# A change to a kernel

A Trainium2 kernel in raw Bass. Each change is traced through the code before it is run; then its result is given, and at the end why.

## The inputs

From the reference program:

~~~python
D_MODEL = 1024
BATCH = 1
SEQ = 1024
DEPTH = 1
HEAD_DIM = 64
ATTN_HEADS = 8
ATTN_KV_HEADS = 2
ATTN_GROUP = ATTN_HEADS // ATTN_KV_HEADS
WINDOW = 128
ATTN_WIDTH = ATTN_HEADS * HEAD_DIM
ATTN_KV_WIDTH = ATTN_KV_HEADS * HEAD_DIM
RET_HEADS = 4
RET_HEAD_DIM = 128
RET_WIDTH = RET_HEADS * RET_HEAD_DIM
RET_CHUNK = 128
PEER_HEADS = 8
PEER_N_KEYS = 128
PEER_N_EXPERTS = PEER_N_KEYS * PEER_N_KEYS
PEER_QUERY_DIM = 256
PEER_HALF_DIM = PEER_QUERY_DIM // 2
PEER_TOPK = 16
PEER_BLOCK = 128
DEEPNORM_ALPHA = (2 * DEPTH) ** 0.25
DEEPNORM_BETA = (8 * DEPTH) ** -0.25
LN_EPS = 1e-5
GN_EPS = 1e-5
IN_SPLITS = (ATTN_WIDTH, ATTN_KV_WIDTH, ATTN_KV_WIDTH, RET_WIDTH, RET_WIDTH, RET_WIDTH, RET_WIDTH, D_MODEL, D_MODEL)
IN_WIDTH = sum(IN_SPLITS)
V_COLUMN_GROUPS = (2, 5)
kernel_name = "hybrid_swa_retention_peer_deepnorm"
_drawn_inputs = setup_inputs
def setup_inputs(seed: int = 0) -> dict:
    key = jax.random.key(seed)
    ks = jax.random.split(key, 16)
    f32 = jnp.float32
    def normal(k, shape, scale):
        return jax.random.normal(k, shape, f32) * scale
    col_scale = np.concatenate([np.full((w,), DEEPNORM_BETA if i in V_COLUMN_GROUPS else 1.0, np.float32)
                                for i, w in enumerate(IN_SPLITS)])
    return {
        "x": normal(ks[0], (BATCH, SEQ, D_MODEL), 1.0),
        "w_in": normal(ks[1], (DEPTH, D_MODEL, IN_WIDTH), D_MODEL ** -0.5) * jnp.asarray(col_scale),
        "attn_sinks": normal(ks[2], (DEPTH, ATTN_HEADS), 0.5),
        "ret_gn_gain": 1.0 + normal(ks[3], (DEPTH, RET_WIDTH), 0.02),
        "w_attn_branch": normal(ks[4], (DEPTH, ATTN_WIDTH, D_MODEL), DEEPNORM_BETA * ATTN_WIDTH ** -0.5),
        "w_ret_branch": normal(ks[5], (DEPTH, RET_WIDTH, D_MODEL), DEEPNORM_BETA * RET_WIDTH ** -0.5),
        "w_out": normal(ks[6], (DEPTH, D_MODEL, D_MODEL), DEEPNORM_BETA * D_MODEL ** -0.5),
        "ln_mix_gain": 1.0 + normal(ks[7], (DEPTH, D_MODEL), 0.02),
        "ln_mix_bias": normal(ks[8], (DEPTH, D_MODEL), 0.02),
        "w_peer_query": normal(ks[9], (DEPTH, D_MODEL, PEER_HEADS * PEER_QUERY_DIM), D_MODEL ** -0.5),
        "peer_sub_keys": normal(ks[10], (DEPTH, 2, PEER_N_KEYS, PEER_HALF_DIM), PEER_HALF_DIM ** -0.5),
        "peer_down": normal(ks[11], (DEPTH, PEER_N_EXPERTS, D_MODEL), D_MODEL ** -0.5),
        "peer_up": normal(ks[12], (DEPTH, PEER_N_EXPERTS, D_MODEL), DEEPNORM_BETA),
        "ln_ffn_gain": 1.0 + normal(ks[13], (DEPTH, D_MODEL), 0.02),
        "ln_ffn_bias": normal(ks[14], (DEPTH, D_MODEL), 0.02),
    }
def setup_inputs(seed=0):
    import zlib
    import numpy as np
    out = dict(_drawn_inputs(seed))
    spreads = {}
    factors = {'attn_sinks': 4.683, 'ret_gn_gain': 5.16, 'ln_ffn_gain': 2.741, 'ln_ffn_bias': 2.873}
    for name, (base, spread) in spreads.items():
        noise = np.random.default_rng([zlib.crc32(name.encode()), seed]).standard_normal(out[name].shape)
        drawn = base * np.exp(spread * noise) if base else spread * noise
        out[name] = __import__('jax').numpy.asarray(drawn.astype(out[name].dtype))
    for name, factor in factors.items():
        out[name] = (out[name] * factor).astype(out[name].dtype)
    return out
~~~

## The kernel

This version passes the check below. Parts that the changes do not touch are left out, as marked.

~~~python
from contextlib import ExitStack
import concourse.bass as bass
import numpy as np
from concourse import mybir
F32 = mybir.dt.float32
U32 = mybir.dt.uint32
ALU = mybir.AluOpType
ACT = mybir.ActivationFunctionType
AX = mybir.AxisListType.X
P = 128
D = 1024
KD = D // P
S = 1024
TILES = 2
NT = TILES * P
BLOCKS = S // NT
HD, KVH, GROUP = 64, 2, 4
AH = KVH * GROUP
RH = 4
PH, TOPK, NK = 8, 16, 128
SLOTS = PH * TOPK
ALPHA = float(2.0 ** 0.25)
EPS = 1e-5
FAR = 1.0e30
LOWEST = -3.0e38
RING = 10
PAIR = 2
GROUPS = TILES * SLOTS // PAIR
TGROUPS = SLOTS // PAIR
_ROUNDS = -(-GROUPS // (RING // PAIR))
_SHORT = _ROUNDS * (RING // PAIR) - GROUPS
PLACE = [j for r in range(_ROUNDS) for j in range(RING // PAIR - ((r + 1) * _SHORT // _ROUNDS > r * _SHORT // _ROUNDS))]
WRING = 3
BANKS = 6
PICKS = ["rows", "columns", "softmax"]
PARTS = (
    [("kv",), ("qa", 0), ("qa", 1), ("scores", 0, 0), ("qr", 0), ("turn", 0, 0), ("scores", 0, 1),
     ("qr", 1), ("pv", 0, 0), ("turn", 0, 1), ("scores", 1, 0), ("kr", 0), ("pv", 0, 1), ("turn", 1, 0),
     ("scores", 1, 1), ("kr", 1), ("pv", 1, 0), ("turn", 1, 1), ("vr", 0), ("pv", 1, 1), ("vr", 1),
     ("gr", 0), ("ret_scores", 0), ("gr", 1), ("ret_out", 0), ("gate", 0), ("ret_turn", 0),
     ("ret_scores", 1), ("gate", 1), ("ret_out", 1), ("ret_turn", 1)]
    + [p for m in range(0, KD, 2)
       for p in ([("gate", m), ("gate", m + 1)] if m else []) + [("branch", m), ("branch", m + 1)]]
    + [("out", n) for n in range(4)] + [("norm", 0), ("x1turn", 0), ("norm", 1), ("x1turn", 1)]
    + [p for h in range(PH) for p in (("query", h), ("halves", h))]
    + [("pick", 0, s) for s in PICKS] + [("publish",)]
)
TAIL = tuple([("rank", h) for h in range(PH)] + [("pick", 1, s) for s in PICKS])
TAIL_EVERY = 2
TAIL_GROUPS = TAIL_EVERY * len(TAIL)
_LONG = ("halves", "kv", "qa", "qr", "kr", "vr", "gr", "gate", "out", "query", "scores", "ret_out", "norm")
EFFORT = np.cumsum([4 if p[0] in _LONG or p[0] == "pick" else 2 for p in PARTS]).tolist()
PAIRS = [p for p in PARTS if p[0] in ("kv", "qa", "qr", "kr", "vr", "gr", "gate", "out", "query")
         or (p[0] == "branch" and p[1] % 2 == 0)]
PAIR_AT = {p: n for n, p in enumerate(PAIRS)}
for _m in range(1, KD, 2):
    PAIR_AT[("branch", _m)] = PAIR_AT[("branch", _m - 1)]
USES = []
# ... lines 59 to 61 left out
USE_AT = {u: n for n, u in enumerate(USES)}
LAST_USE = [USE_AT[(p[0], p[1] + 1, 0) if p[0] == "branch" else (*p, 0)] for p in PAIRS]
BANK_USES = [len(range(b, len(USES), BANKS)) for b in range(BANKS)]
BUF_PAIRS = [len(range(b, len(PAIRS), WRING)) for b in range(WRING)]
C_IDENT, C_DIST, C_RMASK, C_QDEC, C_KDEC, C_IOTA, C_END = np.cumsum([0, P, 2 * P, RH * P, RH * P, RH, TOPK]).tolist()
R_MG, R_MB, R_FG, R_FB, R_GN, R_SINK, R_END = np.cumsum([0, D, D, D, D, RH * P, AH]).tolist()
def log_gammas():
    return np.log1p(-(2.0 ** (-5.0 - np.arange(RH, dtype=np.float32)))).astype(np.float32)
# ... lines 70 to 75 left out
    pos = np.arange(P, dtype=np.float32)
# ... lines 77 to 83 left out
def build(nc, xT_d, xn_d, w_d, keys_d, const_d, par_d, rows_d, out_d):
    slopes = [float(2.0 ** (-8.0 * (h + 1) / AH)) for h in range(AH)]
    chunk_decay = [float(np.exp(np.float32(P) * g)) for g in log_gammas()]
    with ExitStack() as ctx:
        def sb(name, shape, dt=F32):
            return ctx.enter_context(nc.sbuf_tensor(name, shape, dt))
        def sem(name):
            return ctx.enter_context(nc.semaphore(name))
        ps = ctx.enter_context(nc.psum_tensor("ps", [P, 8, 512], F32))
# ... lines 93 to 99 left out
        iota = const[:, C_IOTA:C_END]
# ... lines 101 to 103 left out
        rows = sb("rows", [P, RING, 2, D])
# ... lines 105 to 127 left out
        onehot = gates[:, :, :, :].rearrange("p a b n -> p (a b n)").rearrange("p (s a) -> p s a", a=TOPK)
# ... lines 129 to 138 left out
        idxf, posf = (qd[:, 2 * i:2 * i + 2, :] for i in range(2))
        part_e = ret[:, 0:2 * SLOTS].rearrange("p (a s) -> p a s", a=2)
        posu = ret[:, 2 * SLOTS:].bitcast(U32).rearrange("p (a s) -> p a s", a=2)
        topv = sb("topv", [P, PH, TOPK])
        topp = sb("topp", [P, SLOTS], U32)
# ... lines 144 to 149 left out
        hdot = sb("hdot", [P, 2, PAIR])
        hact = sb("hact", [P, 2, PAIR])
        diag = sb("diag", [P, 2, PAIR, P])
# ... lines 153 to 167 left out
        mix_step, fin_step = sem("mix_step"), sem("fin_step")
        published = sem("published")
        gathered = [sem(f"gathered{b}") for b in range(RING)]
        dots_done, gelu_done, diag_ready = sem("dots_done"), sem("gelu_done"), sem("diag_ready")
        up_done, acc_read = sem("up_done"), sem("acc_read")
# ... lines 173 to 175 left out
        def at(b, per, n):
            return b * per + n
        def started(b):
            return not isinstance(b, int) or b > 0
        def filled(b, *use):
            return at(b, len(USES), USE_AT[use] + 1)
        def bank_no(*use):
            return USE_AT[use] % BANKS
        def bank_of(*use):
            return ps[:, bank_no(*use), :]
        def free(b, *use):
            return at(b, BANK_USES[bank_no(*use)], USE_AT[use] // BANKS + 1)
        def stands(b, *uses):
            last = {bank_no(*u): u for u in sorted(uses, key=USE_AT.get)}
            return [(emptied[n], free(b, *u) + 1) for n, u in last.items()]
        def buffer(g, i):
            return PLACE[g] * PAIR + i
        def arrived(b, g):
            return at(b, 16 * PLACE.count(PLACE[g]), 16 * PLACE[:g + 1].count(PLACE[g]))
        def used_before(b, g):
            n = max([m for m in range(g) if PLACE[m] == PLACE[g]], default=None)
            if n is None:
                return at(b, GROUPS, max(m for m in range(GROUPS) if PLACE[m] == PLACE[g]) + 1 - GROUPS) if started(b) else None
            return at(b, GROUPS, n + 1)
        def settle(eng):
            eng.sem_inc(passed[eng is pool_engine], 1)
        def spread(g, mix, done):
            if g < TAIL_GROUPS:
                return
            share = EFFORT[-1] * (g - TAIL_GROUPS + 1) / (GROUPS - TAIL_GROUPS - 4)
            goal = sum(effort <= share for effort in EFFORT)
            while done[0] < goal:
                next(mix)
                done[0] += 1
        block = ctx.enter_context(nc.Block())
        @block.sync
        def _(sp):
            def loads(b):
                if started(b):
                    sp.wait_ge(bank_full, at(b, len(USES), 0))
                sp.dma_start(xT[:, :, :], xT_d[bass.ds(b, 1)].rearrange("b p k n -> (b p) k n")).then_inc(xT_landed, 16)
                for n, pair in enumerate(PAIRS):
                    if n >= WRING:
                        sp.wait_ge(bank_full, at(b, len(USES), LAST_USE[n - WRING] + 1))
                    elif started(b):
                        last = max(m for m in range(len(PAIRS)) if m % WRING == n)
                        sp.wait_ge(bank_full, at(b - 1, len(USES), LAST_USE[last] + 1))
                    sp.dma_start(weights[:, n % WRING].rearrange("p u k c -> p (u k c)"),
                                 w_d[n]).then_inc(landed[n % WRING], 16)
                    if isinstance(b, int) and n == 0:
                        sp.dma_start(const[:, :], const_d).then_inc(const_landed, 16)
                    if isinstance(b, int) and n == WRING - 1:
                        sp.dma_start(par[:, :], par_d).then_inc(par_landed, 16)
                        sp.dma_start(keys[:, :, :], keys_d).then_inc(keys_landed, 16)
                    if pair == ("gate", 5):
                        sp.wait_ge(bank_full, filled(b, "ret_turn", 1, 0))
                        sp.dma_start(x1n[:, :, :],
                                     xn_d[bass.ds(b, 1)].rearrange("b p t d -> (b p) t d")).then_inc(xn_landed, 16)
            loads(0)
            with sp.Fori(1, BLOCKS) as b:
                loads(b)
        @block.gpsimd
        def _(pool):
            def gathers(b):
                for g in range(GROUPS):
                    t, s0 = g // TGROUPS, (g % TGROUPS) * PAIR
                    if g % TGROUPS == 0:
                        pool.wait_ge(published, at(b, TILES, t + 1))
                    if used_before(b, g) is not None:
                        pool.wait_ge(up_done, used_before(b, g))
                        settle(pool)
                    for i in range(PAIR):
                        buf = buffer(g, i)
                        pool.indirect_dma_start(
                            out=rows[:, buf].rearrange("p a d -> p (a d)"), out_offset=None, in_=rows_d,
                            in_offset=bass.IndirectOffsetOnAxis(ap=expert[:, t, s0 + i:s0 + i + 1], axis=0),
                        ).then_inc(gathered[buf], 16)
            gathers(0)
            with pool.Fori(1, BLOCKS) as b:
                gathers(b)
        @block.scalar
        def _(act):
            def copy(out, use, b, scale=1.0, part=None):
                act.wait_ge(bank_full, filled(b, *use))
                bank = bank_of(*use)
                act.activation(out, bank if part is None else bank[part], ACT.Copy, scale=scale).then_inc(emptied[bank_no(*use)], 1)
            def mixer(b, parts=PARTS):
                for part in parts:
                    kind, *pos = part
                    if kind == "qa":
                        i = pos[0]
                        if i == 0 and started(b):
                            act.wait_ge(published, at(b, TILES, 0))
                        copy(qT[:, 2 * i:2 * i + 2, :].rearrange("p j n -> p (j n)"), (*part, 0), b, HD ** -0.5)
                    elif kind in ("qr", "kr"):
# ... lines 271 to 274 left out
                    elif kind == "scores":
                        c, h = pos
                        n = c * KVH + h
                        lo = P if isinstance(b, int) and b == 0 and c == 0 else 0
                        act.wait_ge(max_ready, at(b, 2 * KVH, n + 1))
                        for j in range(GROUP):
                            act.activation(probs[:, j, lo:], probs[:, j, lo:], ACT.Exp, bias=small[:, 4 + j:5 + j],
                                           accum_out=small[:, 12 + j:13 + j])
                        act.activation(small[:, 16:20], small[:, 8:12], ACT.Exp).then_inc(exp_done, 1)
                    elif kind == "turn":
                        c, h = pos
                        for k in range(2):
                            copy(probsT[:, k, :], (*part, k), b)
                    elif kind == "pv":
                        c, h = pos
                        half = slice(HD * h, HD * h + HD)
                        act.wait_ge(bank_full, filled(b, *part, 0))
                        bank = bank_of(*part, 0)
                        act.activation(attnT[half, :, c * P:c * P + P],
                                             bank[half].rearrange("p (j n) -> p j n", j=GROUP), ACT.Copy).then_inc(emptied[bank_no(*part, 0)], 1)
                    elif kind in ("gr", "gate"):
                        n = pos[0]
                        act.wait_ge(bank_full, filled(b, *part, 0))
                        bank = bank_of(*part, 0)
                        if kind == "gate":
                            for bank_emptied, turn in stands(b, ("branch", n - 2, 0) if n >= 2 else ("gr", n, 0)):
                                act.wait_ge(bank_emptied, turn)
                        elif started(b):
                            for bank_emptied, turn in stands(b - 1, ("branch", KD - 2 + n, 0)):
                                act.wait_ge(bank_emptied, turn)
                        ins = act.activation(gates[:, n % 2].rearrange("p a n -> p (a n)"), bank, ACT.Exp, scale=-1.0)
                        if kind == "gate":
# ... lines 307 to 309 left out
                    elif kind == "ret_turn":
                        c = pos[0]
                        act.wait_ge(bank_full, filled(b, *part, 0))
                        bank = bank_of(*part, 0)
                        act.activation(retT[:, :, c * P:c * P + P],
                                             bank.rearrange("p (h n) -> p h n", h=RH), ACT.Copy).then_inc(emptied[bank_no(*part, 0)], 1)
                    elif kind == "x1turn":
                        t = pos[0]
                        for i in range(2):
                            act.wait_ge(bank_full, filled(b, *part, i))
                            bank = bank_of(*part, i)
                            act.activation(xT[:, 4 * i:4 * i + 4, t * P:t * P + P],
                                                 bank.rearrange("p (k n) -> p k n", k=4), ACT.Copy).then_inc(emptied[bank_no(*part, i)], 1)
                    elif kind == "halves":
                        h = pos[0]
                        act.wait_ge(bank_full, filled(b, *part, 0))
                        bank = bank_of(*part, 0)
                        act.activation(kept[:, h].rearrange("p a n -> p (a n)"), bank[:, 2 * NK:], ACT.Copy).then_inc(scores_kept, 1)
                    elif kind == "query":
                        copy(queryT[:, :, :].rearrange("p a n -> p (a n)"), (*part, 0), b)
                    elif kind == "pick" and pos[1] == "softmax":
                        t = pos[0]
                        act.wait_ge(gdiff_ready, at(b, TILES, t + 1))
                        act.activation(topv[:, :, :], topv[:, :, :], ACT.Exp).then_inc(gexp_done, 1)
                    yield
            def peer(b, mix):
                done = [0]
                tail = mixer(b, TAIL)
                for g in range(GROUPS):
                    act.wait_ge(dots_done, at(b, GROUPS, g + 1))
                    if g > 1:
                        act.wait_ge(diag_ready, at(b, GROUPS, g - 1))
                    act.activation(hact[:, g % 2, :], hdot[:, g % 2, :], ACT.Gelu).then_inc(gelu_done, 1)
                    if g < TAIL_GROUPS and g % TAIL_EVERY == 0:
                        next(tail)
                    if mix:
                        spread(g, mix, done)
                    if g == TGROUPS + 12:
                        store(b, 0)
                store(b, 1)
            def store(b, t):
                act.wait_ge(out_ready, at(b, TILES, t + 1))
                act.dma_start(out_d[bass.ds(b, 1), t].rearrange("b p d -> (b p) d"), y[:, :]).then_inc(stored, 16)
            act.sem_inc(stored, 16)
            for _ in mixer(0):
                pass
            with act.Fori(0, BLOCKS - 1) as b:
                peer(b, mixer(b + 1))
            peer(BLOCKS - 1, None)
            act.wait_ge(stored, 16 * (TILES * BLOCKS + 1))
        @block.tensor
        def _(pe):
            def mixer(b, parts=PARTS):
                for part in parts:
                    kind, *pos = part
# ... lines 365 to 518 left out
                                                 queryT[:, half, t * P:t * P + P], keys[:, half, :],
                                                 start=True, stop=True)
                        last.then_inc(bank_full, 1)
                    yield
            def up(b, g):
                t, s0 = g // TGROUPS, (g % TGROUPS) * PAIR
                if g == TGROUPS:
                    pe.wait_ge(acc_read, at(b, TILES, 1))
                pe.wait_ge(diag_ready, at(b, GROUPS, g + 1))
                for i in range(PAIR):
                    buf = buffer(g, i)
                    for n in range(2):
                        last = pe.matmul(acc[:, n * 512:n * 512 + 512], diag[:, g % 2, i, :],
                                         rows[:, buf, 1, n * 512:n * 512 + 512],
                                         start=s0 + i == 0, stop=s0 + i == SLOTS - 1, skip_group_check=True)
                last.then_inc(up_done, 1)
            def peer(b, mix):
                done = [0]
                for g in range(GROUPS):
                    if mix:
                        spread(g, mix, done)
                    if g:
                        up(b, g - 1)
                up(b, GROUPS - 1)
            for _ in mixer(0):
                pass
            with pe.Fori(0, BLOCKS - 1) as b:
                peer(b, mixer(b + 1))
            peer(BLOCKS - 1, None)
        @block.vector
        def _(dve):
            def mixer(b, parts=PARTS):
                chain = 0 if parts is PARTS else MIX_STEPS
                def count():
                    nonlocal chain
                    chain += 1
                    return at(b, MIX_STEPS + TAIL_STEPS, chain)
                def top16(vals, ids, src, scratch):
                    dve.max(vals[:, 0:8], src).then_inc(mix_step, 1)
                    dve.wait_ge(mix_step, count())
                    settle(dve)
                    dve.max_index(ids[:, 0:8], vals[:, 0:8], src)
                    dve.match_replace(scratch, vals[:, 0:8], src, LOWEST).then_inc(mix_step, 1)
                    dve.wait_ge(mix_step, count())
                    settle(dve)
                    dve.max(vals[:, 8:16], scratch).then_inc(mix_step, 1)
                    dve.wait_ge(mix_step, count())
                    settle(dve)
                    return dve.max_index(ids[:, 8:16], vals[:, 8:16], scratch)
                def combine(t, h):
                    sums = cand[:, h % 2, :]
                    dve.tensor_tensor(sums.rearrange("p (i j) -> p i j", i=TOPK),
                                      val[:, t, 0, h].unsqueeze(2).to_broadcast([P, TOPK, TOPK]),
                                      val[:, t, 1, h].unsqueeze(1).to_broadcast([P, TOPK, TOPK]), ALU.add).then_inc(mix_step, 1)
                    dve.wait_ge(mix_step, count())
                    settle(dve)
                    top16(topv[:, h, :], topp[:, h * TOPK:(h + 1) * TOPK], sums, rest[:, 0, :]).then_inc(mix_step, 1)
                    dve.wait_ge(mix_step, count())
                    settle(dve)
                for part in parts:
# ... lines 579 to 588 left out
                    elif kind == "scores":
# ... lines 590 to 602 left out
                        for bank_emptied, turn in stands(b, (*part, 0), (*part, 1)):
                            dve.wait_ge(bank_emptied, turn)
                        dve.tensor_reduce(small[:, 0:4], probs[:, :, lo:], AX, ALU.max).then_inc(mix_step, 1)
                        dve.wait_ge(mix_step, count())
                        sinks = par[:, R_SINK + h * GROUP:R_SINK + (h + 1) * GROUP]
                        dve.tensor_tensor(small[:, 0:4], small[:, 0:4], sinks, ALU.max).then_inc(mix_step, 1)
                        dve.wait_ge(mix_step, count())
                        dve.tensor_scalar(small[:, 4:8], small[:, 0:4], -1.0, None, ALU.mult)
                        dve.tensor_tensor(small[:, 8:12], sinks, small[:, 0:4], ALU.subtract).then_inc(max_ready, 1)
                        dve.wait_ge(exp_done, at(b, 2 * KVH, c * KVH + h + 1))
                        dve.tensor_tensor(small[:, 20:24], small[:, 12:16], small[:, 16:20], ALU.add).then_inc(mix_step, 1)
                        dve.wait_ge(mix_step, count())
                        dve.reciprocal(small[:, 24:28], small[:, 20:24]).then_inc(mix_step, 1)
# ... lines 616 to 626 left out
                    elif kind == "gr":
# ... lines 628 to 631 left out
                        dve.wait_ge(swish_exp, at(b, 2, i + 1))
                        dve.tensor_scalar(e, e, 1.0, None, ALU.add).then_inc(mix_step, 1)
                        dve.wait_ge(mix_step, count())
                        dve.reciprocal(e, e).then_inc(mix_step, 1)
# ... lines 636 to 652 left out
                    elif kind == "ret_scores":
# ... lines 654 to 662 left out
                        for bank_emptied, turn in stands(b, ("qr", 0, 0), ("qr", 1, 0)):
                            dve.wait_ge(bank_emptied, turn)
                        dve.tensor_tensor(qd[:, :, :], qrT[:, :, c * P:c * P + P], qdec, ALU.mult).then_inc(qd_ready, 1)
                    elif kind == "ret_out":
                        c = pos[0]
# ... lines 668 to 685 left out
                        for bank_emptied, turn in stands(b, (*part, 0), ("gr", 0, 0), ("gr", 1, 0)):
                            dve.wait_ge(bank_emptied, turn)
                        dve.tensor_tensor(ret[:, :], ret[:, :], swish[:, c, :], ALU.mult).then_inc(ret_ready, 1)
                        dve.wait_ge(bank_full, filled(b, *part, 1))
                        bank = bank_of(*part, 1)
# ... lines 691 to 695 left out
                    elif kind == "branch":
# ... lines 697 to 699 left out
                        g = gates[:, m % 2].rearrange("p a n -> p (a n)")
                        dve.tensor_tensor(g, g, bank, ALU.mult).then_inc(mix_step, 1)
                        dve.wait_ge(mix_step, count())
                        ins = dve.tensor_tensor(merged[:, m, :], g[:, 0:NT], g[:, NT:], ALU.add)
                        ins.then_inc(emptied[bank_no(*part, 0)], 1)
                    elif kind == "out":
# ... lines 706 to 711 left out
                        dve.scalar_tensor_tensor(out=to, in0=to, scalar=ALPHA,
                                                       in1=bank.rearrange("p (t n) -> p t n", t=TILES),
                                                       op0=ALU.mult, op1=ALU.add).then_inc(emptied[bank_no(*part, 0)], 1)
                    elif kind == "norm":
                        t = pos[0]
# ... lines 717 to 726 left out
                        dve.tensor_scalar(x1n[:, t, :], x1n[:, t, :], mv[:, 0, 0:1], rstd[:, 0:1],
                                               ALU.subtract, ALU.mult).then_inc(mix_step, 1)
                        dve.wait_ge(mix_step, count())
                        dve.tensor_tensor(x1n[:, t, :], x1n[:, t, :], par[:, R_MG:R_MB], ALU.mult).then_inc(mix_step, 1)
                        dve.wait_ge(mix_step, count())
                        dve.tensor_tensor(x1n[:, t, :], x1n[:, t, :], par[:, R_MB:R_FG], ALU.add).then_inc(x1_ready, 1)
                    elif kind == "halves":
                        h = pos[0]
                        dve.wait_ge(scores_kept, at(b, PH, h + 1))
                        bank = bank_of(*part, 0)
                        settle(dve)
# ... lines 738 to 743 left out
                        h = pos[0]
                        for half in range(2):
                            top16(val[:, 1, half, h, :], idx[:, 1, half, h, :], kept[:, h, half, :],
                                  rest[:, half, 0:NK])
                        combine(1, h)
                    elif kind == "pick":
                        t, s = pos
                        if s == "rows":
                            dve.tensor_copy(idxf[:, :, :], idx[:, t].rearrange("p a h k -> p a (h k)")).then_inc(mix_step, 1)
                            dve.wait_ge(mix_step, count())
                        if s in ("rows", "columns"):
                            a = int(s == "columns")
                            dve.tensor_scalar(posu[:, a, :], topp[:, :], *((4, None, ALU.logical_shift_right)
                                                   if a == 0 else (TOPK - 1, None, ALU.bitwise_and))).then_inc(mix_step, 1)
                            dve.wait_ge(mix_step, count())
                            dve.tensor_copy(posf[:, a, :], posu[:, a, :]).then_inc(mix_step, 1)
                            dve.wait_ge(mix_step, count())
                            for part_no in range(2):
                                slots = slice(part_no * SLOTS // 2, (part_no + 1) * SLOTS // 2)
                                dve.tensor_tensor(onehot, posf[:, a, slots].unsqueeze(2).to_broadcast([P, SLOTS // 2, TOPK]),
                                                  iota.unsqueeze(1).to_broadcast([P, SLOTS // 2, TOPK]), ALU.is_equal).then_inc(mix_step, 1)
                                dve.wait_ge(mix_step, count())
                                hot = onehot.rearrange("p (h s) a -> p h s a", h=PH // 2)
                                ids = idxf[:, a, slots].rearrange("p (h a) -> p h a", h=PH // 2)
                                dve.tensor_tensor(hot, hot, ids.unsqueeze(2).to_broadcast([P, PH // 2, TOPK, TOPK]), ALU.mult).then_inc(mix_step, 1)
                                dve.wait_ge(mix_step, count())
                                dve.tensor_reduce(part_e[:, a, slots], onehot, AX, ALU.add).then_inc(mix_step, 1)
                                dve.wait_ge(mix_step, count())
                        else:
                            dve.scalar_tensor_tensor(out=expert_next[:, t, :], in0=part_e[:, 0, :], scalar=float(NK),
                                                     in1=part_e[:, 1, :], op0=ALU.mult, op1=ALU.add)
                            dve.tensor_copy(gsum[:, 0, :], topv[:, :, 0]).then_inc(mix_step, 1)
                            dve.wait_ge(mix_step, count())
                            dve.tensor_tensor(topv[:, :, :], topv[:, :, :],
                                              gsum[:, 0, :].unsqueeze(2).to_broadcast([P, PH, TOPK]),
                                              ALU.subtract).then_inc(gdiff_ready, 1)
                            dve.wait_ge(gexp_done, at(b, TILES, t + 1))
                            dve.tensor_reduce(gsum[:, 0, :], topv[:, :, :], AX, ALU.add).then_inc(mix_step, 1)
                            dve.wait_ge(mix_step, count())
                            dve.reciprocal(gsum[:, 1, :], gsum[:, 0, :]).then_inc(mix_step, 1)
                            dve.wait_ge(mix_step, count())
                            dve.tensor_tensor(gate_next[:, t, :].rearrange("p (h k) -> p h k", h=PH), topv[:, :, :],
                                                   gsum[:, 1, :].unsqueeze(2).to_broadcast([P, PH, TOPK]), ALU.mult).then_inc(mix_step, 1)
                            dve.wait_ge(mix_step, count())
                    elif kind == "publish":
# ... lines 789 to 792 left out
            def inverse_root(step, count, out, var, tmp):
                dve.tensor_scalar(var, var, EPS, None, ALU.add).then_inc(step, 1)
                dve.wait_ge(step, count())
                dve.tensor_scalar(tmp.bitcast(U32), var.bitcast(U32), 1, None, ALU.logical_shift_right).then_inc(step, 1)
                dve.wait_ge(step, count())
                dve.tensor_scalar(out.bitcast(U32), tmp.bitcast(U32), -1.0, float(0x5F3759DF), ALU.mult, ALU.add).then_inc(step, 1)
                dve.wait_ge(step, count())
                for _ in range(3):
                    dve.scalar_tensor_tensor(out=tmp, in0=out, scalar=-0.5, in1=out, op0=ALU.mult, op1=ALU.mult).then_inc(step, 1)
                    dve.wait_ge(step, count())
                    dve.tensor_tensor(tmp, tmp, var, ALU.mult).then_inc(step, 1)
                    dve.wait_ge(step, count())
                    dve.scalar_tensor_tensor(out=out, in0=tmp, scalar=1.5, in1=out, op0=ALU.add, op1=ALU.mult).then_inc(step, 1)
                    dve.wait_ge(step, count())
            def publish(t):
                dve.tensor_copy(gate[:, t, :], gate_next[:, t, :])
                dve.tensor_copy(x1[:, t, :], x1n[:, t, :])
                dve.tensor_copy(expert[:, t, :], expert_next[:, t, :]).then_inc(published, 1)
            def finish(b, t):
                n = 0
                def count():
                    nonlocal n
                    n += 1
                    return at(b, FIN_STEPS * TILES, FIN_STEPS * t + n)
                dve.wait_ge(up_done, at(b, GROUPS, TGROUPS * (t + 1)))
                dve.wait_ge(stored, at(b, 16 * TILES, 16 * (t + 1)))
                dve.scalar_tensor_tensor(out=y[:, :], in0=x1[:, t, :], scalar=ALPHA, in1=acc,
                                         op0=ALU.mult, op1=ALU.add).then_inc(acc_read, 1)
                dve.wait_ge(acc_read, at(b, TILES, t + 1))
                for i in range(2):
                    ins = dve.bn_stats(fstats[:, i, :], y[:, i * 512:i * 512 + 512])
                ins.then_inc(fin_step, 1)
                dve.wait_ge(fin_step, count())
                settle(dve)
                dve.bn_aggr(fmv[:, :], fstats[:, :, :].rearrange("p a s -> p (a s)")).then_inc(fin_step, 1)
                dve.wait_ge(fin_step, count())
                inverse_root(fin_step, count, frstd[:, :], fmv[:, 1:2], roottmp[:, 0:1])
                dve.tensor_scalar(y[:, :], y[:, :], fmv[:, 0:1], frstd[:, 0:1], ALU.subtract, ALU.mult).then_inc(fin_step, 1)
                dve.wait_ge(fin_step, count())
                dve.tensor_tensor(y[:, :], y[:, :], par[:, R_FG:R_FB], ALU.mult).then_inc(fin_step, 1)
                dve.wait_ge(fin_step, count())
                dve.tensor_tensor(y[:, :], y[:, :], par[:, R_FB:R_GN], ALU.add).then_inc(out_ready, 1)
                assert n == FIN_STEPS
            MIX_STEPS, TAIL_STEPS, FIN_STEPS = 218, 109, 16
            def dots(b, g):
                t = g // TGROUPS
                for i in range(PAIR):
                    buf = buffer(g, i)
                    dve.wait_ge(gathered[buf], arrived(b, g))
                    ins = dve.tensor_tensor_reduce(rows[:, buf, 0, :], rows[:, buf, 0, :], x1[:, t, :], 1.0, 0.0,
                                                   ALU.mult, ALU.add, hdot[:, g % 2, i:i + 1])
                ins.then_inc(dots_done, 1)
            def diagonals(b, g):
                t, s0 = g // TGROUPS, (g % TGROUPS) * PAIR
                dve.wait_ge(gelu_done, at(b, GROUPS, g + 1))
                if g > 1:
                    dve.wait_ge(up_done, at(b, GROUPS, g - 1))
                for i in range(PAIR):
                    ins = dve.tensor_scalar(diag[:, g % 2, i, :], ident, hact[:, g % 2, i:i + 1],
                                            gate[:, t, s0 + i:s0 + i + 1], ALU.mult, ALU.mult)
                ins.then_inc(diag_ready, 1)
            def peer(b, mix):
                done = [0]
                tail = mixer(b, TAIL)
                for g in range(GROUPS):
                    dots(b, g)
                    if g:
                        diagonals(b, g - 1)
                    if g < TAIL_GROUPS:
                        if g % TAIL_EVERY == 0:
                            next(tail)
                    elif g == TAIL_GROUPS:
                        publish(1)
                    if mix:
                        spread(g - 1, mix, done)
                    if g == TGROUPS + 1:
                        finish(b, 0)
                diagonals(b, GROUPS - 1)
                finish(b, 1)
            for bank in range(BANKS):
                dve.sem_inc(emptied[bank], 1)
            dve.memset(small[:, :], 0.0)
            dve.memset(probs[:, :, :], 0.0)
            dve.memset(kT[:, 2, :], 0.0)
            dve.memset(v[:, 2, :], 0.0)
            dve.memset(state[:, :], 0.0).then_inc(state_zeroed, 1)
            dve.wait_ge(state_zeroed, 1)
            for _ in mixer(0):
                pass
            with dve.Fori(0, BLOCKS - 1) as b:
                peer(b, mixer(b + 1))
            peer(BLOCKS - 1, None)
def kernel(**inputs):
    import numpy as _np
    import concourse.bacc as _bacc
    from concourse import mybir as _mybir
    from concourse.bass_utils import run_bass_kernel_spmd as _run
    a = {k: _np.asarray(v) for k, v in inputs.items()}
    x = a["x"][0]
    splits = _np.cumsum([0, AH * HD, KVH * HD, KVH * HD, RH * P, RH * P, RH * P, RH * P, D, D])
    qa, ka, va, qr, kr, vr, gr, ga, gb = (a["w_in"][0][:, splits[i]:splits[i + 1]] for i in range(9))
    def unit(w):
        return w.reshape(-1, P, P).transpose(1, 0, 2)
    heads = _np.concatenate([_np.r_[j * HD:(j + 1) * HD, (j + GROUP) * HD:(j + GROUP + 1) * HD] for j in range(GROUP)])
    qa = qa[:, heads]
    wa, wr = a["w_attn_branch"][0][heads], a["w_ret_branch"][0]
    wo, wq = a["w_out"][0], a["w_peer_query"][0]
    def col(w, n):
        return unit(w[:, n * P:(n + 1) * P])
    def pair(p):
        kind, i = p[0], p[1] if len(p) > 1 else 0
        if kind == "kv":
            return col(ka, 0), col(va, 0)
        if kind == "gate":
            return col(ga, i), col(gb, i)
        if kind == "branch":
            return tuple(_np.concatenate([col(wa, m), col(wr, m)], axis=1) for m in (i, i + 1))
        w = {"qa": qa, "qr": qr, "kr": kr, "vr": vr, "gr": gr, "out": wo, "query": wq}[kind]
        return col(w, 2 * i), col(w, 2 * i + 1)
    weights = _np.stack([_np.stack(pair(p), axis=1).reshape(P, 2 * D) for p in PAIRS])
    par = _np.concatenate([a[n][0] for n in ("ln_mix_gain", "ln_mix_bias", "ln_ffn_gain", "ln_ffn_bias",
                                             "ret_gn_gain", "attn_sinks")])
    arrays = {
        "xT_dram": x.T.reshape(KD, P, BLOCKS, NT).transpose(2, 1, 0, 3),
        "xn_dram": x.reshape(BLOCKS, TILES, P, D).transpose(0, 2, 1, 3),
        "weights_dram": weights,
        "keys_dram": a["peer_sub_keys"][0].transpose(2, 0, 1),
        "const_dram": constants(),
        "par_dram": _np.broadcast_to(par, (P, len(par))),
        "rows_dram": _np.concatenate([a["peer_down"][0], a["peer_up"][0]], axis=1),
    }
    arrays = {k: _np.ascontiguousarray(v) for k, v in arrays.items()}
    nc = _bacc.Bacc("TRN2", target_bir_lowering=False, num_devices=1)
    args = [nc.dram_tensor(k, v.shape, _mybir.dt.from_np(v.dtype), kind="ExternalInput").ap()
            for k, v in arrays.items()]
    out = nc.dram_tensor("out_dram", (BLOCKS, TILES, P, D), F32, kind="ExternalOutput").ap()
    build(nc, *args, out)
    r = _run(nc, [arrays], core_ids=[0])
    return r.results[0]["out_dram"].reshape(1, S, D)
~~~

## The check

Each version is built for the chip and then run in the instruction-level simulator with its race detector on. The run must end, and the outputs must be finite and agree with the reference within bounds. A version can fail by a data race, a semaphore race, a deadlock, NaN or inf, wrong values, a read of memory that it has not written, or a refusal by the build. The simulator fills memory that was never written with NaN and refuses most reads of bytes that still belong to an earlier tile. The race detector takes semaphore waits and drains, with what follows from them, as order. Queue order serves between TensorE's matmuls and transposes, except in the row-tile case below; on another engine it does not order a compute instruction's write after an earlier compute instruction's read, whatever the distance. It also counts as data races, when nothing orders them, two engines on one PSUM bank and 32-partition quadrant, reads included; two matmuls from different row tiles of one tiling mode into one bank and quadrant; and two Pool instructions in which different Q7 cores both read or both write the same 16 partitions, the cores being counted from each operand's start partition. A wait on an engine's compute instruction covers its earlier compute instructions. Most reads of SBUF or PSUM bytes last written under another tensor's name are refused, padding included.

## Change 1, to the kernel above

~~~diff
--- before.py
+++ after.py
@@ -32,7 +32,7 @@
 PLACE = [j for r in range(_ROUNDS) for j in range(RING // PAIR - ((r + 1) * _SHORT // _ROUNDS > r * _SHORT // _ROUNDS))]
 WRING = 3
 BANKS = 6
-PICKS = ["rows", "columns", "softmax"]
+PICKS = [("rows", 0), ("rows", 1), ("columns", 0), ("columns", 1), ("softmax", 0)]
 PARTS = (
     [("kv",), ("qa", 0), ("qa", 1), ("scores", 0, 0), ("qr", 0), ("turn", 0, 0), ("scores", 0, 1),
      ("qr", 1), ("pv", 0, 0), ("turn", 0, 1), ("scores", 1, 0), ("kr", 0), ("pv", 0, 1), ("turn", 1, 0),
@@ -43,11 +43,14 @@
        for p in ([("gate", m), ("gate", m + 1)] if m else []) + [("branch", m), ("branch", m + 1)]]
     + [("out", n) for n in range(4)] + [("norm", 0), ("x1turn", 0), ("norm", 1), ("x1turn", 1)]
     + [p for h in range(PH) for p in (("query", h), ("halves", h))]
-    + [("pick", 0, s) for s in PICKS] + [("publish",)]
+    + [("pick", 0, *s) for s in PICKS] + [("publish",)]
 )
-TAIL = tuple([("rank", h) for h in range(PH)] + [("pick", 1, s) for s in PICKS])
-TAIL_EVERY = 2
-TAIL_GROUPS = TAIL_EVERY * len(TAIL)
+TAIL = tuple([("rank", h) for h in range(PH)] + [("pick", 1, *s) for s in PICKS])
+HEAD = 5
+TAIL_AT = [HEAD + 2 * h for h in range(PH)] + [HEAD + 2 * PH + n for n in range(len(PICKS))]
+TAIL_END = TAIL_AT[-1] + 1
+AHEAD = 3
+MIX_END = GROUPS - 7
 _LONG = ("halves", "kv", "qa", "qr", "kr", "vr", "gr", "gate", "out", "query", "scores", "ret_out", "norm")
 EFFORT = np.cumsum([4 if p[0] in _LONG or p[0] == "pick" else 2 for p in PARTS]).tolist()
 PAIRS = [p for p in PARTS if p[0] in ("kv", "qa", "qr", "kr", "vr", "gr", "gate", "out", "query")
@@ -199,11 +202,11 @@
             return at(b, GROUPS, n + 1)
         def settle(eng):
             eng.sem_inc(passed[eng is pool_engine], 1)
-        def spread(g, mix, done):
-            if g < TAIL_GROUPS:
-                return
-            share = EFFORT[-1] * (g - TAIL_GROUPS + 1) / (GROUPS - TAIL_GROUPS - 4)
+        def spread(g, mix, done, ahead=False):
+            share = EFFORT[-1] * (g - TAIL_END + 1) / (MIX_END - TAIL_END)
             goal = sum(effort <= share for effort in EFFORT)
+            if ahead:
+                goal = max(goal, min(AHEAD, g - TAIL_END + AHEAD + 1))
             while done[0] < goal:
                 next(mix)
                 done[0] += 1
@@ -332,30 +335,39 @@
                         act.wait_ge(gdiff_ready, at(b, TILES, t + 1))
                         act.activation(topv[:, :, :], topv[:, :, :], ACT.Exp).then_inc(gexp_done, 1)
                     yield
-            def peer(b, mix):
+            def gelu(b, g):
+                act.wait_ge(dots_done, at(b, GROUPS, g + 1))
+                if g > 1:
+                    act.wait_ge(diag_ready, at(b, GROUPS, g - 1))
+                act.activation(hact[:, g % 2, :], hdot[:, g % 2, :], ACT.Gelu).then_inc(gelu_done, 1)
+            def head(b):
+                for g in range(HEAD):
+                    gelu(b, g)
+                if started(b):
+                    store(b - 1, 1)
+            def body(b, mix):
                 done = [0]
                 tail = mixer(b, TAIL)
-                for g in range(GROUPS):
-                    act.wait_ge(dots_done, at(b, GROUPS, g + 1))
-                    if g > 1:
-                        act.wait_ge(diag_ready, at(b, GROUPS, g - 1))
-                    act.activation(hact[:, g % 2, :], hdot[:, g % 2, :], ACT.Gelu).then_inc(gelu_done, 1)
-                    if g < TAIL_GROUPS and g % TAIL_EVERY == 0:
+                for g in range(HEAD, GROUPS):
+                    gelu(b, g)
+                    if g in TAIL_AT:
                         next(tail)
                     if mix:
-                        spread(g, mix, done)
-                    if g == TGROUPS + 12:
+                        spread(g - 1, mix, done)
+                    if g == TGROUPS + 8:
                         store(b, 0)
-                store(b, 1)
             def store(b, t):
                 act.wait_ge(out_ready, at(b, TILES, t + 1))
                 act.dma_start(out_d[bass.ds(b, 1), t].rearrange("b p d -> (b p) d"), y[:, :]).then_inc(stored, 16)
             act.sem_inc(stored, 16)
             for _ in mixer(0):
                 pass
+            head(0)
             with act.Fori(0, BLOCKS - 1) as b:
-                peer(b, mixer(b + 1))
-            peer(BLOCKS - 1, None)
+                body(b, mixer(b + 1))
+                head(b + 1)
+            body(BLOCKS - 1, None)
+            store(BLOCKS - 1, 1)
             act.wait_ge(stored, 16 * (TILES * BLOCKS + 1))
         @block.tensor
         def _(pe):
@@ -522,8 +534,8 @@
                     yield
             def up(b, g):
                 t, s0 = g // TGROUPS, (g % TGROUPS) * PAIR
-                if g == TGROUPS:
-                    pe.wait_ge(acc_read, at(b, TILES, 1))
+                if g % TGROUPS == 0 and (g or started(b)):
+                    pe.wait_ge(acc_read, at(b, TILES, g // TGROUPS))
                 pe.wait_ge(diag_ready, at(b, GROUPS, g + 1))
                 for i in range(PAIR):
                     buf = buffer(g, i)
@@ -532,19 +544,25 @@
                                          rows[:, buf, 1, n * 512:n * 512 + 512],
                                          start=s0 + i == 0, stop=s0 + i == SLOTS - 1, skip_group_check=True)
                 last.then_inc(up_done, 1)
-            def peer(b, mix):
+            def head(b):
+                if started(b):
+                    up(b - 1, GROUPS - 1)
+                for g in range(HEAD - 1):
+                    up(b, g)
+            def body(b, mix):
                 done = [0]
-                for g in range(GROUPS):
+                for g in range(HEAD, GROUPS):
                     if mix:
-                        spread(g, mix, done)
-                    if g:
-                        up(b, g - 1)
-                up(b, GROUPS - 1)
+                        spread(g, mix, done, ahead=True)
+                    up(b, g - 1)
             for _ in mixer(0):
                 pass
+            head(0)
             with pe.Fori(0, BLOCKS - 1) as b:
-                peer(b, mixer(b + 1))
-            peer(BLOCKS - 1, None)
+                body(b, mixer(b + 1))
+                head(b + 1)
+            body(BLOCKS - 1, None)
+            up(BLOCKS - 1, GROUPS - 1)
         @block.vector
         def _(dve):
             def mixer(b, parts=PARTS):
@@ -747,28 +765,27 @@
                                   rest[:, half, 0:NK])
                         combine(1, h)
                     elif kind == "pick":
-                        t, s = pos
-                        if s == "rows":
+                        t, s, side = pos
+                        if (s, side) == ("rows", 0):
                             dve.tensor_copy(idxf[:, :, :], idx[:, t].rearrange("p a h k -> p a (h k)")).then_inc(mix_step, 1)
                             dve.wait_ge(mix_step, count())
                         if s in ("rows", "columns"):
                             a = int(s == "columns")
-                            dve.tensor_scalar(posu[:, a, :], topp[:, :], *((4, None, ALU.logical_shift_right)
-                                                   if a == 0 else (TOPK - 1, None, ALU.bitwise_and))).then_inc(mix_step, 1)
+                            slots = slice(side * SLOTS // 2, (side + 1) * SLOTS // 2)
+                            dve.tensor_scalar(posu[:, a, slots], topp[:, slots], *((4, None, ALU.logical_shift_right)
+                                              if a == 0 else (TOPK - 1, None, ALU.bitwise_and))).then_inc(mix_step, 1)
                             dve.wait_ge(mix_step, count())
-                            dve.tensor_copy(posf[:, a, :], posu[:, a, :]).then_inc(mix_step, 1)
+                            dve.tensor_copy(posf[:, a, slots], posu[:, a, slots]).then_inc(mix_step, 1)
                             dve.wait_ge(mix_step, count())
-                            for part_no in range(2):
-                                slots = slice(part_no * SLOTS // 2, (part_no + 1) * SLOTS // 2)
-                                dve.tensor_tensor(onehot, posf[:, a, slots].unsqueeze(2).to_broadcast([P, SLOTS // 2, TOPK]),
-                                                  iota.unsqueeze(1).to_broadcast([P, SLOTS // 2, TOPK]), ALU.is_equal).then_inc(mix_step, 1)
-                                dve.wait_ge(mix_step, count())
-                                hot = onehot.rearrange("p (h s) a -> p h s a", h=PH // 2)
-                                ids = idxf[:, a, slots].rearrange("p (h a) -> p h a", h=PH // 2)
-                                dve.tensor_tensor(hot, hot, ids.unsqueeze(2).to_broadcast([P, PH // 2, TOPK, TOPK]), ALU.mult).then_inc(mix_step, 1)
-                                dve.wait_ge(mix_step, count())
-                                dve.tensor_reduce(part_e[:, a, slots], onehot, AX, ALU.add).then_inc(mix_step, 1)
-                                dve.wait_ge(mix_step, count())
+                            dve.tensor_tensor(onehot, posf[:, a, slots].unsqueeze(2).to_broadcast([P, SLOTS // 2, TOPK]),
+                                              iota.unsqueeze(1).to_broadcast([P, SLOTS // 2, TOPK]), ALU.is_equal).then_inc(mix_step, 1)
+                            dve.wait_ge(mix_step, count())
+                            hot = onehot.rearrange("p (h s) a -> p h s a", h=PH // 2)
+                            ids = idxf[:, a, slots].rearrange("p (h a) -> p h a", h=PH // 2)
+                            dve.tensor_tensor(hot, hot, ids.unsqueeze(2).to_broadcast([P, PH // 2, TOPK, TOPK]), ALU.mult).then_inc(mix_step, 1)
+                            dve.wait_ge(mix_step, count())
+                            dve.tensor_reduce(part_e[:, a, slots], onehot, AX, ALU.add).then_inc(mix_step, 1)
+                            dve.wait_ge(mix_step, count())
                         else:
                             dve.scalar_tensor_tensor(out=expert_next[:, t, :], in0=part_e[:, 0, :], scalar=float(NK),
                                                      in1=part_e[:, 1, :], op0=ALU.mult, op1=ALU.add)
@@ -818,6 +835,7 @@
                 dve.wait_ge(stored, at(b, 16 * TILES, 16 * (t + 1)))
                 dve.scalar_tensor_tensor(out=y[:, :], in0=x1[:, t, :], scalar=ALPHA, in1=acc,
                                          op0=ALU.mult, op1=ALU.add).then_inc(acc_read, 1)
+                yield
                 dve.wait_ge(acc_read, at(b, TILES, t + 1))
                 for i in range(2):
                     ins = dve.bn_stats(fstats[:, i, :], y[:, i * 512:i * 512 + 512])
@@ -827,13 +845,15 @@
                 dve.bn_aggr(fmv[:, :], fstats[:, :, :].rearrange("p a s -> p (a s)")).then_inc(fin_step, 1)
                 dve.wait_ge(fin_step, count())
                 inverse_root(fin_step, count, frstd[:, :], fmv[:, 1:2], roottmp[:, 0:1])
+                yield
                 dve.tensor_scalar(y[:, :], y[:, :], fmv[:, 0:1], frstd[:, 0:1], ALU.subtract, ALU.mult).then_inc(fin_step, 1)
                 dve.wait_ge(fin_step, count())
                 dve.tensor_tensor(y[:, :], y[:, :], par[:, R_FG:R_FB], ALU.mult).then_inc(fin_step, 1)
                 dve.wait_ge(fin_step, count())
                 dve.tensor_tensor(y[:, :], y[:, :], par[:, R_FB:R_GN], ALU.add).then_inc(out_ready, 1)
                 assert n == FIN_STEPS
-            MIX_STEPS, TAIL_STEPS, FIN_STEPS = 218, 109, 16
+                yield
+            MIX_STEPS, TAIL_STEPS, FIN_STEPS = 222, 113, 16
             def dots(b, g):
                 t = g // TGROUPS
                 for i in range(PAIR):
@@ -851,24 +871,31 @@
                     ins = dve.tensor_scalar(diag[:, g % 2, i, :], ident, hact[:, g % 2, i:i + 1],
                                             gate[:, t, s0 + i:s0 + i + 1], ALU.mult, ALU.mult)
                 ins.then_inc(diag_ready, 1)
-            def peer(b, mix):
-                done = [0]
-                tail = mixer(b, TAIL)
-                for g in range(GROUPS):
+            def head(b):
+                output = finish(b - 1, 1) if started(b) else None
+                for g in range(HEAD):
                     dots(b, g)
                     if g:
                         diagonals(b, g - 1)
-                    if g < TAIL_GROUPS:
-                        if g % TAIL_EVERY == 0:
-                            next(tail)
-                    elif g == TAIL_GROUPS:
+                    elif started(b):
+                        diagonals(b - 1, GROUPS - 1)
+                    if output and 1 <= g <= 3:
+                        next(output)
+            def body(b, mix):
+                done = [0]
+                tail = mixer(b, TAIL)
+                output = finish(b, 0)
+                for g in range(HEAD, GROUPS):
+                    dots(b, g)
+                    diagonals(b, g - 1)
+                    if g in TAIL_AT:
+                        next(tail)
+                    if g == TAIL_END:
                         publish(1)
                     if mix:
                         spread(g - 1, mix, done)
-                    if g == TGROUPS + 1:
-                        finish(b, 0)
-                diagonals(b, GROUPS - 1)
-                finish(b, 1)
+                    if TGROUPS + 1 <= g <= TGROUPS + 3:
+                        next(output)
             for bank in range(BANKS):
                 dve.sem_inc(emptied[bank], 1)
             dve.memset(small[:, :], 0.0)
@@ -879,9 +906,14 @@
             dve.wait_ge(state_zeroed, 1)
             for _ in mixer(0):
                 pass
+            head(0)
             with dve.Fori(0, BLOCKS - 1) as b:
-                peer(b, mixer(b + 1))
-            peer(BLOCKS - 1, None)
+                body(b, mixer(b + 1))
+                head(b + 1)
+            body(BLOCKS - 1, None)
+            diagonals(BLOCKS - 1, GROUPS - 1)
+            for _ in finish(BLOCKS - 1, 1):
+                pass
 def kernel(**inputs):
     import numpy as _np
     import concourse.bacc as _bacc
~~~

### Trace

1. Hunks in order.
- `PICKS` gives ("rows",0), ("rows",1), ("columns",0), ("columns",1), ("softmax",0). `HEAD=5`, `TAIL_AT`, `TAIL_END`, `AHEAD`, `MIX_END` are new.
- `spread` gets a new share and an `ahead` flag.
- ACT: `peer` becomes `gelu`, `head`, `body`. The stores of tile 1 move into the next block's head, and ACT now calls `spread(g - 1)`.
- PE: `up` waits on `acc_read` at g=0 too. `up(b-1, 127)` moves into `head(b)`.
- DVE pick: one slot half per part, touching posu, posf, onehot (gates) and part_e.
- `finish` becomes a generator. The step constants become 222 and 113.
- DVE `peer` becomes `head` and `body`. `diagonals(b-1, 127)` and `finish(b-1, 1)` move into `head(b)`.

2. Constants. GROUPS = 2*128/2 = 128 and TGROUPS = 64. TAIL_AT = 5, 7, ..., 19, then 21 to 25: 13 entries for 8 ranks and 5 picks. TAIL_END = 26 and MIX_END = 121. No generator is advanced past its parts by the tail.

3. Spread. On DVE and ACT at trip g, the share is E*(g-26)/95. At g=26 it is 0, and `effort <= 0` matches nothing. At g=121 it is exactly E, so all parts have been taken. PE at trip g has E*(g-25)/95 and completes at g=120. Ahead: at g=22, min(3, 0) = 0; at 23, 24 and 25 it is 1, 2, 3, meaning kv, qa0, qa1. The goal never exceeds the part count.

4. Step counts. The old pick took 1 + 2*(2+6) + 4 = 21 steps. The new one takes 1 + 4*5 + 4 = 25. That is +4 in both mixer and tail: 218 to 222 and 109 to 113. The tail ends at g=25 on DVE and mixer(b+1) starts after 26, so the shared chain on `mix_step` stays in order. `finish` still has 16 steps, spread over three `next` calls and unbroken by another `fin_step` user.

5. Split pick. Does anything read a half before it is written? posu[a, slots] is written, waited on, copied to posf[a, slots], waited on, then compared. onehot is rewritten by each part after the reduce's wait. The softmax part reads all of part_e after four halves. ACT tests `pos[1] == "softmax"`, and pos is now (t, s, side), so it still matches. Closed.

6. Can PE's early parts block? At trip 23 PE runs the kv part of block b+1. SP's load of xT waits on `bank_full` at the end of block b's uses, which mixer(b) reached one body earlier. The lines with PE's projection waits and the USES list are left out (partly left out: constants, mixer), so nothing is claimed of them. For a PE part in spread(g), its partner on DVE runs at trip g+1, after diagonals(g), which needs ups through g-2. PE has issued those before stopping. No cycle shows.

7. acc. `up(b, 0)` for a later block starts with `start=True` and overwrites acc, while `finish(b-1, 1)` must have read it. The new wait `pe.wait_ge(acc_read, at(b, TILES, 0))` asks for 2b, and the second finish of block b-1 raises it to 2b. DVE reaches that at head trip 1, needing up_done = 128b, and PE issues `up(b-1, 127)` first in its head. Neither race nor deadlock.

8. y and stores. finish(b,0) waits `stored` >= 32b+16, which is the initial 16 plus 2b stores. ACT issues store(b-1,1) after its five gelus, and DVE's last piece of finish comes at head trip 3. DVE trip 4 needs gelus 0 to 3 only. Closed.

9. x1 and gate of tile 1. `finish(b-1,1)` reads x1[:,1,:] at head trip 1, and publish(1) rewrites it at trip 26. The second `next` waits on `acc_read`, which covers the read and the earlier diagonals(b-1, 127) reading gate. Closed.

10. hact and hdot across the seam. gelu(b,0) has no diag_ready wait. It waits for dots_done of dots(b,0), issued after diagonals(b-1,126), the last reader of hact[:,0]. A wait on an engine's compute instruction covers its earlier compute instructions, so that is ordered. Closed.

11. diag across the seam. In `diagonals`, the guard is `if g > 1: dve.wait_ge(up_done, at(b, GROUPS, g - 1))`, so g=0 and g=1 carry no wait on PE. Formerly `finish(b, 1)` closed the block with up_done at 128(b+1) before the next block's diagonals. What stands there now?
DVE head(b), b>0:
- g=0: dots(b,0), then diagonals(b-1,127), waiting up_done >= 128(b-1)+126 = 128b-2. That covers ups 0 to 125. It writes diag[:,1].
- g=1: dots(b,1), then diagonals(b,0), writing diag[:,0], and only then `next(output)`, whose first wait is up_done >= 128b.
The last reader of diag[:,0] is up(b-1,126), which brings up_done to 128b-1. The printed waits so far reach only 128b-2.

12. Could the gathers supply the missing order? _ROUNDS = 26, _SHORT = 2. Rounds 12 and 25 are short, so groups 124 to 127 have places 0, 1, 2, 3. For g=0 the gather waits 128b-3. For g=1 (place 1, last m=125) it waits 126-128 = -2, i.e. 128b-2, hence ups through 125. dots(b,1) waits on those gathers and brings no more. The gather of g=2 would cover up 126, but DVE waits for it a trip later. gelu(b,0) waits only on dots_done. The PE mixer's `bank_full` marks end by PE trip 120, before up(126). No semaphore orders up(b-1,126)'s read of diag[:,0] before the write.

13. diagonals(b,1) at head trip 2 follows the `next(output)` wait for 128b, so diag[:,1] is safe. The hole is diag[:,0] alone, first at b=1, inside the Fori body between `body(b, ...)` and `head(b + 1)`, with no barrier printed between them.

14. Weighing. Counts, acc, y and hact close. The diag[:,0] write at head trip 1 against up(b-1,126) is unordered on every schedule. The DVE and PE are independent processors that order only through semaphores, as the Trainium skill's "The Big Picture" states. In timing, up(126) has probably finished by then, so values may be right, yet the detector goes by waits. Forecast: a data race on diag between VectorE's write and TensorE's read.

Verdict before the run: it fails with a data race (chance of passing: 5 in 100).

### Result

The version failed with a data race.

~~~text
RaceCondition: Single-core race (core 0)
WRITE(diag) without proper synchronization with prior op READ(diag) which is PE instruction #2202, but this WRITE is only synchronized with PE instructions through #2200.
Prior Instruction I-7136 :  PE Matmult out=[dt.float32@ps_set+3584:[[4096, 128], [1, 512]]] in=[dt.float32@rows_set+9728:[[20480, 128], [1, 512]], dt.float32@diag_set:[[512, 128], [1, 128]]] start_tensor_calc=False stop_tensor_calc=False tile_size=(128, 128) tile_position=(0, 0) 
Current Instruction I-12015 : DVE TensorScalarPtr wait:S[gelu_done]>=R[DVE_tmp_12012] out=[dt.float32@diag_set:[[512, 128], [1, 128]]] in=[dt.float32@const_set:[[1428, 128], [1, 128]], dt.float32@hact_set:[[4, 128], [1, 1]], dt.float32@gate_set:[[256, 128], [1, 1]]] op0=AluOpType.mult reverse0=False op1=AluOpType.mult reverse1=False apply_transpose=False is_tensor_scalar_addr=False is_scalar_tensor_tensor=False is_tensor_tensor_scan=False negate_second_output=False 
~~~

## Trying a fix

Steps 11 to 13 found it: PE #2202, reading `diag` at offset 0 and buffer 4, belongs to `up(b-1, 126)`; DVE's write in `diagonals(b, 0)` is covered only through #2200. The guard `g > 1` must also admit later blocks, counting ups across the seam.

~~~diff
--- before.py
+++ after.py
@@ -866,5 +866,5 @@
                 t, s0 = g // TGROUPS, (g % TGROUPS) * PAIR
                 dve.wait_ge(gelu_done, at(b, GROUPS, g + 1))
-                if g > 1:
+                if g > 1 or started(b):
                     dve.wait_ge(up_done, at(b, GROUPS, g - 1))
                 for i in range(PAIR):
~~~

For later blocks, g=0 now waits for 128b-1, hence `up(b-1, 126)`, and g=1 for 128b, hence `up(b-1, 127)`. PE issues both on `diag_ready` marks that DVE has already raised, so no cycle appears. Block 0 keeps no wait at g=0 and g=1. The count 128b-1 is a register expression like those of the gathers. The remaining risk is a second race in left-out lines that this one hid. Chance of passing: 88 in 100.

The patched version passed the check.

The pass confirms that waiting through `up(b-1, 126)` closes the race, and no second one showed; the patched version was not run on a chip. The patch cures the fault. The new wait at g=1 adds no order, since `next(output)` has already waited for 128b. Only the unsafe overlap of `diagonals(b, 0)` with that up is given up. Calling `next(output)` before `diagonals` at head trip 1 would also serve, but waits for all 128b ups.

## Why change 1 failed

The rule comes from the check: a write must be ordered after another engine's earlier read of the same bytes by semaphore waits or drains, with what follows from them. Before change 1, `finish(b, 1)` closed each block after all its ups, which made a guard skipping groups 0 and 1 safe. A chip is exposed too: the Trainium skill's "The Big Picture" calls unsynchronised concurrent access to one memory a real hazard. Corruption on a chip was not run.

The trace in hindsight. The forecast before change 1's run was right. Step 11 decided it, and step 12 rightly excluded the gathers.

Step 6 is false for the ahead parts: "its partner on DVE runs at trip g+1". PE takes kv at trip 23, while EFFORT totals 254, so DVE first reaches kv's effort of 4 at trip 28.

Step 6 also left open the PE mixer waits and USES, which are not printed. The patched version keeps the ahead schedule and passes, which settles that doubt for the simulator, along with the seam reasoning on acc, y, hact and the step counts.

To carry over. When a wait that closes a block is moved past the next block's first writes, recheck every guard that left those writes without a wait because of it. Compute the last reader's semaphore value across the seam and compare it with what the waits before the write reach.
